# A change to a kernel

A Trainium2 kernel in Tile for eight cores. Each change is traced through the code before it is run; then its result is given, and at the end why.

## The inputs

From the reference program:

~~~python
D_MODEL = 1024
BATCH = 1
SEQ = 256
DEPTH = 1
D_MIX = D_MODEL
MOBA_HEADS = 8
MOBA_HEAD_DIM = 64
MOBA_WIDTH = MOBA_HEADS * MOBA_HEAD_DIM
MOBA_BLOCK = 256
MOBA_TOPK = 3
MOBA_QCHUNK = 128
ROPE_THETA = 500000.0
ROPE_DIM = MOBA_HEAD_DIM // 4
DN_HEADS = 4
DN_KEY_DIM = 128
DN_VAL_DIM = 128
DN_QK_WIDTH = DN_HEADS * DN_KEY_DIM
DN_WIDTH = DN_HEADS * DN_VAL_DIM
DN_CONV = 4
DN_CONV_CH = 2 * DN_QK_WIDTH + DN_WIDTH
DN_CHUNK = 64
IN_SPLITS = (MOBA_WIDTH, MOBA_WIDTH, MOBA_WIDTH, MOBA_WIDTH,
             DN_QK_WIDTH, DN_QK_WIDTH, DN_WIDTH, DN_WIDTH, DN_HEADS, DN_HEADS)
D_IN = sum(IN_SPLITS)
NORM_EPS = 1e-6
NEG_INF = -1e30
kernel_name = "hymba_moba_gated_deltanet_layer"
_drawn_inputs = setup_float32
def setup_float32(seed: int = 0) -> dict:
    key = jax.random.key(0)
    ks = jax.random.split(key, 12)
    f32 = jnp.float32
    nrm = lambda k_, shape: jax.random.normal(k_, shape, f32)
    x = nrm(ks[0], (BATCH, SEQ, D_MODEL))
    c = nrm(ks[1], (BATCH, D_MODEL))
    ada_w = nrm(ks[2], (DEPTH, D_MODEL, 3 * D_MODEL)) * (0.5 * D_MODEL ** -0.5)
    ada_b = 0.01 * nrm(ks[3], (DEPTH, 3 * D_MODEL))
    pre_norm_w = 1.0 + 0.02 * nrm(ks[4], (DEPTH, D_MODEL))
    post_norm_w = 1.0 + 0.02 * nrm(ks[5], (DEPTH, D_MODEL))
    w_in = nrm(ks[6], (DEPTH, D_MODEL, D_IN)) * D_MODEL ** -0.5
    conv_w = nrm(ks[7], (DEPTH, DN_CONV, DN_CONV_CH)) * DN_CONV ** -0.5
    a_log = jnp.log(jax.random.uniform(ks[8], (DEPTH, DN_HEADS), f32, 1.0, 16.0))
    dt = jnp.exp(jax.random.uniform(ks[9], (DEPTH, DN_HEADS), f32, math.log(0.001), math.log(0.1)))
    dt_bias = dt + jnp.log(-jnp.expm1(-dt))
    dn_norm_w = 1.0 + 0.02 * nrm(ks[10], (DEPTH, DN_VAL_DIM))
    w_out = nrm(ks[11], (DEPTH, D_MIX, D_MODEL)) * D_MIX ** -0.5
    return {"x": x, "c": c, "ada_w": ada_w, "ada_b": ada_b, "pre_norm_w": pre_norm_w,
            "post_norm_w": post_norm_w, "w_in": w_in, "conv_w": conv_w, "a_log": a_log,
            "dt_bias": dt_bias, "dn_norm_w": dn_norm_w, "w_out": w_out}
def setup_float32(seed=0):
    import zlib
    import numpy as np
    out = dict(_drawn_inputs(seed))
    spreads = {}
    factors = {'ada_b': 4.716, 'pre_norm_w': 6.122, 'post_norm_w': 22.603, 'dn_norm_w': 27.97}
    for name, (base, spread) in spreads.items():
        noise = np.random.default_rng([zlib.crc32(name.encode()), seed]).standard_normal(out[name].shape)
        drawn = base * np.exp(spread * noise) if base else spread * noise
        out[name] = __import__('jax').numpy.asarray(drawn.astype(out[name].dtype))
    for name, factor in factors.items():
        out[name] = (out[name] * factor).astype(out[name].dtype)
    return out
def setup_inputs():
    return {k: jnp.asarray(v).astype(jnp.bfloat16) for k, v in setup_float32(0).items()}
~~~

## The kernel

This version passes the check below. Lines that stand in the diff are not repeated here, as marked.

~~~python
import numpy as np
import ml_dtypes
import concourse.bass as bass
from concourse import mybir
BF = mybir.dt.bfloat16
F32 = mybir.dt.float32
ACT = mybir.ActivationFunctionType
OP = mybir.AluOpType
AX = mybir.AxisListType
GROUPS = [list(range(8))]
NEG = -1e30
def input_shard_spec():
    eight = ("core_a", "core_b", "hbm")
    return {"c": (None, eight), "ada_w": (None, eight, None)}
def _consts():
    i = np.arange(128)
    r, c = i[:, None], i[None, :]
    ident = np.eye(128)
    upper = (r <= c).astype(np.float64)
    ones = np.ones((128, 128))
    same = (r // 16) == (c // 16)
    bd = same.astype(np.float64)
    m_u = np.where(r <= c, 0.0, NEG)
    m_s = np.where(r > c, 0.0, -NEG)
    m_in = (same & (r > c)).astype(np.float64)
    m_int = (same & (r < c)).astype(np.float64)
    m_off = (~same & (r > c)).astype(np.float64)
    m_caus = np.where(r >= c, 0.0, NEG)
    i16 = ((i[:, None] % 16) == np.arange(16)[None, :]).astype(np.float64)
    perm = np.zeros((128, 128))
    for base in (0, 64):
        for a in range(8):
            perm[base + a + 8, base + a] = 1.0
            perm[base + a, base + a + 8] = 1.0
    blk = ((r % 32) == (c % 32)).astype(np.float64)
    t = np.arange(256, dtype=np.float64)
    inv = np.power(500000.0, -np.arange(0, 16, 2, dtype=np.float64) / 16.0)
    ang = t[None, :] * inv[:, None]
    cos = np.ones((128, 256))
    sin = np.zeros((128, 256))
    for base in (0, 64):
        cos[base : base + 8] = np.cos(ang)
        cos[base + 8 : base + 16] = np.cos(ang)
        sin[base : base + 8] = -np.sin(ang)
        sin[base + 8 : base + 16] = np.sin(ang)
    a = np.concatenate([upper, upper, ones, ones, m_u, m_s, m_in, m_int, m_off, bd, i16], axis=1)
    b = np.concatenate([m_caus, perm, blk, cos, sin], axis=1)
    f = lambda z: z.astype(ml_dtypes.bfloat16)
    return f(ident), f(a), f(b)
def kernel(tc, ins, outs):
    nc = tc.nc
    out = outs[0]
    ci, ca, cbm = _consts()
    ci_d = nc.inline_tensor(ci, name="ci")
    ca_d = nc.inline_tensor(ca, name="ca")
    cb_d = nc.inline_tensor(cbm, name="cbm")
    PE, DVE, SC, GP = nc.tensor, nc.vector, nc.scalar, nc.gpsimd
    ld = nc.sync.dma_start
    with tc.sbuf_pool(name="sb", bufs=1) as sb, tc.psum_pool(name="ps", bufs=1) as psp, tc.manual_schedule():
        bk = [psp.tile([128, 512], F32, name=f"bank{i}") for i in range(8)]
        def st(shape, dt=BF, name=None):
            return sb.tile(list(shape), dt, name=name)
        def mm(o, l, r, a=True, z=True, **kw):
            PE.matmul(o, lhsT=l, rhs=r, start=a, stop=z, **kw)
        def coll(out_t):
# ... lines 66 to 74 stand in the diff
        ld(out=x_sb[:, 0, :], in_=xr[:, 0, :])
        ld(out=x_sb[:, 1, :], in_=xr[:, 1, :])
        Ic = st([128, 128], name="Ic")
        ld(out=Ic[:], in_=ci_d[:, :])
        I = Ic[:]
        pid = nc.sync.partition_id()
        par = pid % 2
        hd = pid // 2
        h128 = hd * 128
        wr = ins["w_in"][0, :, :].rearrange("(c p) n -> p c n", p=128)
        wg = st([128, 8, 5], name="wg")
        ld(out=wg[:], in_=wr[:, :, bass.ds(hd + 4096, 5)])
        A = st([128, 1296], name="A")
        ld(out=A[:, 0:768], in_=ca_d[:, 0:768])
        Bc = st([128, 896], name="Bc")
        w1 = st([128, 8, 384], name="w1")
        w2 = st([128, 8, 128], name="w2")
        w3 = st([128, 8, 192], name="w3")
        wo = st([128, 8, 1024], name="wo")
        xg = st([128, 256], name="xg")
        mhalf = st([128, 2], F32, name="mhalf")
        GP.memset(mhalf[:], -0.5)
        phalf = st([128, 2], F32, name="phalf")
        GP.memset(phalf[:], 0.5)
        epsx = st([128, 1], F32, name="epsx")
# ... lines 100 to 107 stand in the diff
        gh128 = ghd * 128
        dpar = DVE.partition_id() % 2
        rows = st([44, 128], name="rows")
        cw3 = ins["conv_w"][0, :, :].rearrange("t (g n) -> t g n", g=3)
# ... lines 112 to 117 stand in the diff
        M_U, M_S = A[:, 512:640], A[:, 640:768]
        M_IN, M_INT, M_OFF, BD = A[:, 768:896], A[:, 896:1024], A[:, 1024:1152], A[:, 1152:1280]
        I16 = A[:, 1280:1296]
        ONE1 = A[:, 256:257]
        M_CAUS, PERM, BLK = Bc[:, 0:128], Bc[:, 128:256], Bc[:, 256:384]
        COS, SIN = Bc[:, 384:640], Bc[:, 640:896]
        ec = st([128, 1], F32, name="ec")
        SC.activation(ec[:], c_sb[:], ACT.Exp, scale=-1.0)
        DVE.tensor_scalar(ec[:], ec[:], 1.0, None, OP.add)
        DVE.reciprocal(ec[:], ec[:])
        scb = st([128, 1], name="scb")
        DVE.tensor_tensor(scb[:], ec[:], c_sb[:], OP.mult)
        pmod = bk[4]
# ... lines 131 to 175 stand in the diff
                junk2[:], x_sb[:, t, 512:1024], 1.0, x_sb[:, t, 512:1024], OP.mult, OP.mult,
                accum_out=ssx[:, 2 * t + 1 : 2 * t + 2],
            )
        def xadd(t):
            DVE.tensor_tensor(lnx[:, t : t + 1], ssx[:, 2 * t : 2 * t + 1], ssx[:, 2 * t + 1 : 2 * t + 2], OP.add)
        def xln(t):
            l1 = lnx[:, t : t + 1]
            SC.activation(l1, l1, ACT.Ln, scale=1.0 / 1024, bias=epsx[:])
            SC.activation(rsx[:, t : t + 1], l1, ACT.Exp, scale=-0.5)
        def xdg(t):
            DVE.tensor_scalar(dgx[:, t, :], I, rsx[:, t : t + 1], None, OP.mult)
# ... lines 187 to 196 stand in the diff
        xadd(1)
# ... lines 198 to 213 stand in the diff
        hT = st([128, 8, 256], name="hT")
        pg = bk[5]
        pk, pv, pq = bk[6][:, 0:256], bk[7][:, 0:256], bk[7][:, 256:512]
        for c in range(8):
            src = bk[c // 2][:, 256 * (c % 2) : 256 * (c % 2) + 256]
            sc, sh = msum[:, 8 + c : 9 + c], msum[:, c : c + 1]
            if c % 2 == 0:
                DVE.tensor_scalar(hT[:, c, :], src, sc, sh, OP.mult, OP.add)
            else:
                SC.activation(hT[:, c, :], src, ACT.Identity, scale=sc, bias=sh)
            for t in range(2):
                mm(pg[:, 8 * t : 8 * t + 5], hT[:, c, 128 * t : 128 * t + 128], wg[:, c, :], c == 0 and t == 0, c == 7 and t == 1)
            mm(pk, w1[:, c, 0:128], hT[:, c, :], c == 0, c == 7)
        def proj_f(p, w, lo, c0=0, c1=8):
            for c in range(c0, c1):
                mm(p, w[:, c, lo : lo + 128], hT[:, c, :], c == 0, c == 7)
        def conv(o, j):
            for t in range(4):
# ... lines 232 to 239 stand in the diff
        au = st([128, 2], F32, name="au")
        DVE.scalar_tensor_tensor(au[:], u[:], -1.0, u[:], OP.mult, OP.max)
        beta = st([128, 2], F32, name="beta")
        SC.activation(beta[:], pgv[:, :, 0], ACT.Exp, scale=-1.0)
        SC.activation(au[:], au[:], ACT.Exp, scale=-1.0)
# ... lines 245 to 257 stand in the diff
        for i, gg in enumerate((gh, gl)):
            mm(pC[:, 0:1], UPP, gg[:, 0:1], i == 0, i == 1)
        for i, gg in enumerate((gh, gl)):
            mm(pC[:, 1:2], ONES, gg[:, 0:1], i == 0, False)
            mm(pC[:, 1:2], UPP, gg[:, 1:2], False, i == 1)
        gc = st([128, 4], F32, name="gc")
        DVE.tensor_copy(gc[:, 0:2], pC)
        DVE.tensor_scalar(gc[:, 2:4], gc[:, 0:2], -1.0, None, OP.mult)
        pG2, pG = bk[1], bk[0]
        for i, gg in enumerate((gh, gl)):
            mm(pG2[:, 0:384], gg[:, 0:1].to_broadcast([128, 128]), UU_1, i == 0, False)
            mm(pG2[:, 256:384], gg[:, 1:2].to_broadcast([128, 128]), UPP, False, False)
        mm(pG2[:, 0:128], I, M_S, False, False)
        mm(pG2[:, 256:384], I, M_S, False, True)
        for i, gg in enumerate((gh, gl)):
            mm(pG[:, 0:384], gg[:, 0:1].to_broadcast([128, 128]), UU1, i == 0, False)
            mm(pG[:, 128:384], gg[:, 1:2].to_broadcast([128, 128]), UU, False, False)
# ... lines 275 to 287 stand in the diff
        SC.activation(DSf[:, 0:128], pG2[:, 0:128], ACT.Exp, bias=gc[:, 0:1], scale=-1.0)
        SC.activation(DSf[:, 128:384], pG2[:, 128:384], ACT.Exp, bias=gc[:, 1:2], scale=-1.0)
        DT = st([128, 3, 128], name="DT")
        DTf = DT[:].rearrange("p a b -> p (a b)")
        SC.activation(DTf[:, 0:256], pG[:, 0:256], ACT.Exp, bias=gc[:, 2:3])
        SC.activation(DTf[:, 256:384], pG[:, 256:384], ACT.Exp, bias=gc[:, 3:4])
        bc2 = lambda m: m.unsqueeze(1).to_broadcast([128, 2, 128])
        DIN = st([128, 2, 128], name="DIN")
        DTIN = st([128, 2, 128], name="DTIN")
        DOFF = st([128, 2, 128], name="DOFF")
        pA = bk[2]
        k0, k1 = kT[:, 0:128], kT[:, 128:256]
        mm(pA[:, 0:128], k0, k0)
        mm(pA[:, 128:256], k1, k1)
        mm(pA[:, 256:384], k1, k0)
        ksq = st([128, 256], name="ksq")
        DVE.tensor_tensor(ksq[:], kT, kT, OP.mult)
# ... lines 305 to 316 stand in the diff
        T = st([128, 2, 128], name="T1")
        pAd = pA[:, 0:256].rearrange("p (a b) -> p a b", a=2)
        DVE.tensor_tensor(K[:], pAd, DIN[:], OP.mult)
        DVE.tensor_scalar(sk[:], pS, 4e-6, None, OP.add)
        ss = st([128, 2], F32, name="ss")
        DVE.reciprocal(ss[:], sk[:])
        DVE.tensor_tensor(DTIN[:], DT[:, 0::2, :], bc2(M_INT), OP.mult)
        DVE.scalar_tensor_tensor(ss[:], ss[:], -1.0, beta[:], OP.mult, OP.mult)
        s_ = lambda b: ss[:, b : b + 1]
        for b in range(2):
            DVE.scalar_tensor_tensor(T[:, b, :], pAd[:, b, :], s_(b), DTIN[:, b, :], OP.mult, OP.mult)
# ... lines 328 to 334 stand in the diff
            for b in range(2):
                mm(p[:, 256 + 128 * b : 384 + 128 * b], T[:, b, :], K[:, b, :])
            if wantT:
                for b in range(2):
                    mm(p[:, 128 * b : 128 * b + 128], K[:, b, :], T[:, b, :])
        def rt_mm(i, K, RT):
            p = RTp[i % 2]
            for b in range(2):
                mm(p[:, 16 * b : 16 * b + 16], K[:, b, :], RT(b))
            return p
        def rt_ev(p, RT, nm):
            r = st([128, 2, 16], name=nm)
            for b in range(2):
                DVE.scalar_tensor_tensor(r[:, b, :], p[:, 16 * b : 16 * b + 16], s_(b), RT(b), OP.mult, OP.add)
            return r
        def tk_ev(p, i):
            K = st([128, 2, 128], name=f"K{i}")
            T = st([128, 2, 128], name=f"T{i}")
            SC.copy(fl(K[:]), p[:, 256:512])
            DVE.tensor_scalar(T[:, 0, :], p[:, 0:128], s_(0), None, OP.mult)
            SC.activation(T[:, 1, :], p[:, 128:256], ACT.Copy, scale=s_(1))
# ... lines 356 to 388 stand in the diff
            DVE.tensor_tensor(
                MT[:, b, :].rearrange("p (a j) -> p a j", j=16),
                RT8[:, b, :].unsqueeze(1).to_broadcast([128, 8, 16]),
                BD.rearrange("p (a j) -> p a j", j=16),
                OP.mult,
            )
        for t in range(2):
            SC.activation(BKt[:, t, :], pV[:, 128 * t : 128 * t + 128], ACT.Copy, scale=bs[:, t : t + 1])
        def y_mm(p, T, Y, add):
            for lo, n, b in ((0, 128, 0), (128, 256, 1)):
                if add:
                    mm(p[:, lo : lo + n], I, Y[:, lo : lo + n], True, False)
                mm(p[:, lo : lo + n], T[:, b, :], Y[:, lo : lo + n], not add, True)
        def ev(i, p, py, wantK):
            NT = st([128, 2, 128], name=f"NT{i}")
            Y = st([128, 384], name=f"Y{i}")
            NK = None
            if wantK:
                NK = st([128, 2, 128], name=f"NK{i}")
                SC.copy(fl(NK[:]), p[:, 256:512])
            for b in range(2):
                DVE.tensor_scalar(NT[:, b, :], p[:, 128 * b : 128 * b + 128], s_(b), None, OP.mult)
            SC.copy(Y[:, 128:384], py[:, 128:384])
            DVE.tensor_copy(Y[:, 0:128], py[:, 0:128])
            return NT, NK, Y
        p = bk[1]
        for b in range(2):
            mm(p[:, 128 * b : 128 * b + 128], KO[:, b, :], MT[:, b, :])
# ... lines 417 to 445 stand in the diff
        h2, cc2 = coll(gall[:])
        pgt = bk[0][:, 400:408]
        for m in range(8):
            mm(pgt[:, m : m + 1], ada[:, 2048 + 128 * m : 2048 + 128 * m + 128], scb[:])
        gpart = st([128, 8], F32, name="gpart")
        DVE.tensor_copy(gpart[:], pgt)
        inc = cc2.remote_dma_broadcast_einops(gall[:], gpart[:], remote_sem=cc2.sems[0], repeat="R p f -> S p R f")
        cc2.wait_inc(cc2.sems[0], inc, acquire=[gall[:]])
        h2.__exit__(None, None, None)
        oall = st([128, 8, 32], name="oall")
        h3, cc3 = coll(oall[:])
        cf32 = st([128, 256], F32, name="cf32")
        GP.tensor_copy(cf32[:, 0:128], I)
        GP.tensor_copy(cf32[:, 128:256], BLK)
        IF, BLKF = cf32[:, 0:128], cf32[:, 128:256]
        dnw = st([128, 64], name="dnw")
        GP.dma_start(out=dnw[:], in_=ins["dn_norm_w"][:, bass.ds(gpar * 64, 64)].to_broadcast([128, 64]))
        pnw = st([128, 256], name="pnw")
        for g in range(4):
            GP.dma_start(
                out=pnw[32 * g : 32 * g + 32, :],
                in_=ins["post_norm_w"][:, 256 * g : 256 * g + 256].to_broadcast([32, 256]),
            )
        p = bk[1]
# ... lines 470 to 479 stand in the diff
        mm(p[:, 128:256], Y4[:, 256:384], I, True, False)
# ... lines 481 to 506 stand in the diff
        mm(po[0][:, 0:128], PT[:, 0:128], U1[:])
        mm(po[1][:, 0:128], PT[:, 128:256], U1[:], True, False)
# ... lines 509 to 569 stand in the diff
        pgb = bk[2]
        gv = gsum[:].rearrange("p (g u) -> p u g", u=2)
        grep = st([128, 2, 4, 32], F32, name="grep")
# ... lines 573 to 578 stand in the diff
        for r in range(8):
            for g4 in range(4):
                mm(
                    py[32 * g4 : 32 * g4 + 32, 0:256], oall[:, r, :], wo[:, r, 256 * g4 : 256 * g4 + 256],
                    r == 0, r == 7, tile_position=(0, 32 * g4),
                )
        ysq = st([128, 1], F32, name="ysq")
        jy = st([128, 256], F32, name="jy")
        SC.activation(jy[:], py[:, 0:256], ACT.Square, accum_out=ysq[:])
        pys = bk[3]
        mm(pys[:, 0:1], BLKF, ysq[:])
        ry = st([128, 1], F32, name="ry")
        SC.activation(ry[:], pys[:, 0:1], ACT.Ln, scale=1.0 / 1024, bias=epsx[:])
        SC.activation(ry[:], ry[:], ACT.Exp, scale=-0.5)
        yg = st([128, 256], F32, name="yg")
        DVE.tensor_tensor(yg[:], py[:, 0:256], gp[:], OP.mult)
        fin = st([128, 256], name="fin")
        od = out[0, :, :].rearrange("(r t) n -> t r n", t=32)
        DVE.scalar_tensor_tensor(fin[:], yg[:], ry[:], xg[:], OP.mult, OP.add)
        incs = []
        for hf in range(2):
            s64 = slice(64 * hf, 64 * hf + 64)
            incs.append(
                cc4.remote_dma_broadcast_einops(
                    fall[s64], fin[s64, :], remote_sem=cc4.sems[hf], repeat="R p f -> S p R f"
                )
            )
        for hf in range(2):
            s64 = slice(64 * hf, 64 * hf + 64)
            cc4.wait_inc(cc4.sems[hf], incs[hf], acquire=[fall[s64]])
            for g in (2 * hf, 2 * hf + 1):
                e = nc.sync if g % 2 == 0 else SC
                e.dma_start(out=od[:, :, 256 * g : 256 * g + 256], in_=fall[32 * g : 32 * g + 32, :, :])
        h4.__exit__(None, None, None)
~~~

## The check

Each version is built for the chip and then run in the instruction-level simulator with its race detector on. The run must end, and the outputs must be finite and agree with the reference within bounds. A version can fail by a data race, a semaphore race, a deadlock, NaN or inf, wrong values, a read of memory that it has not written, or a refusal by the build. The simulator fills memory that was never written with NaN and refuses most reads of bytes that still belong to an earlier tile. Tile gives a tile its slot at its first write; tiles of one tag take their slots in the order in which the code first writes them, while other ready work may be reordered; a deadlock over slots is found when the kernel is built.

## Change 1, to the kernel above

~~~diff
--- before.py
+++ after.py
@@ -66,9 +66,10 @@
             h = tc.collective(replica_groups=GROUPS, shared_outs=[out_t], sems=1)
             return h, h.__enter__()
         ada = st([128, 3072], name="ada")
-        ld(out=ada[:, 0:2048], in_=ins["ada_w"][0, :, 0:2048])
+        ld(out=ada[:, 0:1024], in_=ins["ada_w"][0, :, 0:1024])
         c_sb = st([128, 1], name="c_sb")
         SC.dma_start(out=c_sb[:], in_=ins["c"][0, :].rearrange("(p o) -> p o", o=1))
+        ld(out=ada[:, 1024:2048], in_=ins["ada_w"][0, :, 1024:2048])
         SC.preload_act_table_set("natural_log_exp_and_others")
         x_sb = st([128, 2, 1024], name="x_sb")
         xr = ins["x"][0, :, :].rearrange("(t p) d -> p t d", p=128)
@@ -100,8 +101,6 @@
         GP.memset(epsx[:], 1e-6)
         pad = st([128, 3, 259], name="pad")
         GP.memset(pad[:, :, 0:3], 0.0)
-        mall = st([128, 8, 16], F32, name="mall")
-        h1, cc1 = coll(mall[:])
         gpid = GP.partition_id()
         gpar = gpid % 2
         ghd = gpid // 2
@@ -112,6 +111,11 @@
         GP.dma_start(out=rows[0:12, :], in_=cw3[:, :, bass.ds(gh128, 128)])
         GP.dma_start(out=rows[12:36, :], in_=ins["ada_b"][0, :].rearrange("(m p) -> m p", p=128))
         GP.dma_start(out=rows[36:44, :], in_=ins["pre_norm_w"][0, :].rearrange("(m p) -> m p", p=128))
+        adt = st([128, 2], name="adt")
+        GP.dma_start(out=adt[:, 0:1], in_=ins["a_log"][:, bass.ds(ghd, 1)].to_broadcast([128, 1]))
+        GP.dma_start(out=adt[:, 1:2], in_=ins["dt_bias"][:, bass.ds(ghd, 1)].to_broadcast([128, 1]))
+        mall = st([128, 8, 16], F32, name="mall")
+        h1, cc1 = coll(mall[:])
         UPP, UU1, UU = A[:, 128:256], A[:, 128:512], A[:, 0:256]
         UU_1 = A[:, 0:384]
         ONES = A[:, 256:384]
@@ -131,45 +135,12 @@
         for m in range(16):
             mm(pmod[:, m : m + 1], ada[:, 128 * m : 128 * m + 128], scb[:])
         mpart = st([128, 16], F32, name="mpart")
-        hold = DVE.tensor_copy(mpart[:], pmod[:, 0:16])
-        def warm(b, n):
-            for _ in range(n):
-                mm(b[:], ada[:, 0:128], ada[:, 0:512])
-        warm(bk[7], 5)
-        inc = cc1.remote_dma_broadcast_einops(mall[:], mpart[:], remote_sem=cc1.sems[0], repeat="R p f -> S p R f")
-        first = ld(out=w1[:, 0:4, 0:128], in_=wr[:, 0:4, bass.ds(h128 + 2560, 128)])
-        tc.add_manual_dep(
-            first.ins, hold.ins.name,
-            mybir.DependencyInfo(mybir.DependencyClass.Sync, mybir.DependencyReason.DATA), reason="order",
-        )
-        ld(out=w1[:, 4:8, 0:128], in_=wr[:, 4:8, bass.ds(h128 + 2560, 128)])
-        ld(out=w1[:, :, 256:384], in_=wr[:, :, bass.ds(h128 + 3072, 128)])
-        ld(out=A[:, 768:1296], in_=ca_d[:, 768:1296])
-        ld(out=w1[:, :, 128:256], in_=wr[:, :, bass.ds(h128 + 2048, 128)])
-        ld(out=w3[:, :, 0:64], in_=wr[:, :, bass.ds(pid * 64 + 1024, 64)])
-        ld(out=w3[:, :, 64:128], in_=wr[:, :, bass.ds(pid * 64 + 1536, 64)])
-        ld(out=w3[:, :, 128:192], in_=wr[:, :, bass.ds(pid * 64 + 3584, 64)])
-        ld(out=w2[:, :, 0:64], in_=wr[:, :, bass.ds(pid * 64, 64)])
-        ld(out=w2[:, :, 64:128], in_=wr[:, :, bass.ds(pid * 64 + 512, 64)])
-        ld(out=Bc[:], in_=cb_d[:, :])
-        ld(out=ada[:, 2048:3072], in_=ins["ada_w"][0, :, 2048:3072])
-        wsrc = ins["w_out"][0, :, :].rearrange("(s r p) n -> s p r n", s=2, p=64)
-        ld(out=wo[0:64, :, :], in_=wsrc[0])
-        ld(out=wo[64:128, :, :], in_=wsrc[1])
-        for g in range(4):
-            ld(out=xg[32 * g : 32 * g + 32, :], in_=ins["x"][0, bass.ds(pid * 32, 32), 256 * g : 256 * g + 256])
-        adt = st([128, 2], name="adt")
-        GP.dma_start(out=adt[:, 0:1], in_=ins["a_log"][:, bass.ds(ghd, 1)].to_broadcast([128, 1]))
-        GP.dma_start(out=adt[:, 1:2], in_=ins["dt_bias"][:, bass.ds(ghd, 1)].to_broadcast([128, 1]))
         ssx = st([128, 4], F32, name="ssx")
         junk = st([128, 512], F32, name="junk")
         junk2 = st([128, 512], F32, name="junk2")
         rsx = st([128, 2], F32, name="rsx")
         lnx = st([128, 2], F32, name="lnx")
         dgx = st([128, 2, 128], name="dgx")
-        prow = bk[4][:, 64:108]
-        mm(prow, rows[:], I[0:44, 0:44])
-        pc = st([128, 44], F32, name="pc")
         def xsq(t):
             SC.activation(junk[:], x_sb[:, t, 0:512], ACT.Square, accum_out=ssx[:, 2 * t : 2 * t + 1])
             DVE.scalar_tensor_tensor(
@@ -187,10 +158,40 @@
             for c in range(8):
                 o = 256 * (c % 2) + 128 * t
                 mm(bk[c // 2][:, o : o + 128], x_sb[:, t, 128 * c : 128 * c + 128], dgx[:, t, :])
+        xsq(0)
+        hold = DVE.tensor_copy(mpart[:], pmod[:, 0:16])
+        def warm(b, n):
+            for _ in range(n):
+                mm(b[:], ada[:, 0:128], ada[:, 0:512])
+        warm(bk[7], 5)
+        inc = cc1.remote_dma_broadcast_einops(mall[:], mpart[:], remote_sem=cc1.sems[0], repeat="R p f -> S p R f")
+        first = ld(out=w1[:, 0:4, 0:128], in_=wr[:, 0:4, bass.ds(h128 + 2560, 128)])
+        tc.add_manual_dep(
+            first.ins, hold.ins.name,
+            mybir.DependencyInfo(mybir.DependencyClass.Sync, mybir.DependencyReason.DATA), reason="order",
+        )
+        ld(out=w1[:, 4:8, 0:128], in_=wr[:, 4:8, bass.ds(h128 + 2560, 128)])
+        ld(out=w1[:, :, 256:384], in_=wr[:, :, bass.ds(h128 + 3072, 128)])
+        ld(out=A[:, 768:1296], in_=ca_d[:, 768:1296])
+        ld(out=w2[:, :, 0:64], in_=wr[:, :, bass.ds(pid * 64, 64)])
+        ld(out=w2[:, :, 64:128], in_=wr[:, :, bass.ds(pid * 64 + 512, 64)])
+        ld(out=Bc[:], in_=cb_d[:, :])
+        ld(out=w1[:, :, 128:256], in_=wr[:, :, bass.ds(h128 + 2048, 128)])
+        ld(out=w3[:, :, 0:64], in_=wr[:, :, bass.ds(pid * 64 + 1024, 64)])
+        ld(out=w3[:, :, 64:128], in_=wr[:, :, bass.ds(pid * 64 + 1536, 64)])
+        ld(out=w3[:, :, 128:192], in_=wr[:, :, bass.ds(pid * 64 + 3584, 64)])
+        ld(out=ada[:, 2048:3072], in_=ins["ada_w"][0, :, 2048:3072])
+        wsrc = ins["w_out"][0, :, :].rearrange("(s r p) n -> s p r n", s=2, p=64)
+        ld(out=wo[0:64, :, :], in_=wsrc[0])
+        ld(out=wo[64:128, :, :], in_=wsrc[1])
+        for g in range(4):
+            ld(out=xg[32 * g : 32 * g + 32, :], in_=ins["x"][0, bass.ds(pid * 32, 32), 256 * g : 256 * g + 256])
         cc1.wait_inc(cc1.sems[0], inc, acquire=[mall[:]])
         h1.__exit__(None, None, None)
         msum = st([128, 16], F32, name="msum")
-        xsq(0)
+        prow = bk[4][:, 64:108]
+        mm(prow, rows[:], I[0:44, 0:44])
+        pc = st([128, 44], F32, name="pc")
         xadd(0)
         xsq(1)
         xln(0)
@@ -198,16 +199,12 @@
         xdg(0)
         xln(1)
         DVE.tensor_copy(pc[:], prow)
+        xdg(1)
         DVE.tensor_reduce(msum[:], mall[:].rearrange("p r f -> p f r"), AX.X, OP.add)
         DVE.tensor_tensor(msum[:], msum[:], pc[:, 12:28], OP.add)
-        xdg(1)
         DVE.scalar_tensor_tensor(msum[:, 8:16], msum[:, 8:16], 1.0, pc[:, 36:44], OP.add, OP.mult)
-        ea = st([128, 1], F32, name="ea")
-        SC.activation(ea[:], adt[:, 0:1], ACT.Exp)
-        dtf = st([128, 1], F32, name="dtf")
-        DVE.tensor_copy(dtf[:], adt[:, 1:2])
         dgw = st([128, 12, 128], name="dgw")
-        for g3 in (1, 2, 0):
+        for g3 in (1, 2):
             for t in range(4):
                 j = 3 * t + g3
                 GP.tensor_scalar(dgw[:, j, :], I, pc[:, j : j + 1], None, OP.mult)
@@ -232,8 +229,12 @@
                 mm(o, dgw[:, 3 * t + [2, 1, 0][j], :], pad[:, j, t : t + 256], t == 0, t == 3)
         proj_f(pv, w1, 256)
         SC.copy(pad[:, 1, 3:259], pk)
-        ck, cv, cq = bk[4][:, 0:256], bk[6][:, 0:256], bk[0][:, 0:256]
+        ck, cv, cq = bk[4][:, 0:256], bk[6][:, 0:256], bk[7][:, 0:256]
         conv(ck, 1)
+        ea = st([128, 1], F32, name="ea")
+        SC.activation(ea[:], adt[:, 0:1], ACT.Exp)
+        dtf = st([128, 1], F32, name="dtf")
+        DVE.tensor_copy(dtf[:], adt[:, 1:2])
         pgv = pg[:, 0:16].rearrange("p (t f) -> p t f", t=2)
         u = st([128, 2], F32, name="u")
         DVE.tensor_scalar(u[:], pgv[:, :, 4], dtf[:], None, OP.add)
@@ -245,13 +246,15 @@
         SC.activation(au[:], au[:], ACT.Ln, bias=1.0)
         SC.preload_act_table_set("exp_and_others")
         g = st([128, 2], F32, name="g")
-        DVE.tensor_copy(pad[:, 0, 3:259], pv)
+        for t in range(4):
+            DVE.tensor_scalar(dgw[:, 3 * t, :], I, pc[:, 3 * t : 3 * t + 1], None, OP.mult)
         DVE.scalar_tensor_tensor(g[:], u[:], 0.0, au[:], OP.max, OP.add)
         DVE.tensor_scalar(g[:], g[:], ea[:], -1.0, OP.mult, OP.mult)
         gh = st([128, 2], name="gh")
         gl = st([128, 2], name="gl")
         DVE.tensor_copy(gh[:], g[:])
         DVE.tensor_tensor(gl[:], g[:], gh[:], OP.subtract)
+        DVE.tensor_copy(pad[:, 0, 3:259], pv)
         DVE.tensor_scalar(beta[:], beta[:], 1.0, None, OP.add)
         DVE.reciprocal(beta[:], beta[:])
         pC = bk[5][:, 16:18]
@@ -275,13 +278,14 @@
         mm(pG[:, 0:128], I, M_U, False, False)
         mm(pG[:, 256:384], I, M_U, False, True)
         conv(cv, 0)
+        pm = bk[5][:, 256:512]
+        proj_f(pm, w2, 0)
         th = [st([128, 256], F32, name=f"th{j}") for j in range(3)]
         act = st([128, 3, 256], name="act")
         vT, kT, qT = act[:, 0, :], act[:, 1, :], act[:, 2, :]
         def silu2(j, c):
             SC.activation(th[j][:], c, ACT.Tanh, scale=0.5)
             DVE.scalar_tensor_tensor(act[:, j, :], th[j][:], 1.0, c, OP.add, OP.mult)
-        proj_f(pq, w1, 128)
         silu2(1, ck)
         DS = st([128, 3, 128], name="DS")
         DSf = DS[:].rearrange("p a b -> p (a b)")
@@ -305,12 +309,20 @@
         pS = bk[3][:, 64:66]
         for t in range(2):
             mm(pS[:, t : t + 1], ksq[:, 128 * t : 128 * t + 128], ONE1)
+        qk = st([128, 256], name="qk")
+        SC.copy(qk[:], pm)
         SC.activation(th[0][:], cv, ACT.Tanh, scale=0.5)
-        ptm = bk[5][:, 0:384]
+        rt = st([128, 256], name="rt")
+        qc = st([128, 256], name="qc")
+        mq = st([64, 256], name="mq")
+        mk = st([64, 256], name="mk")
+        proj_f(pq, w1, 128)
+        prm = bk[5][:, 0:256]
+        mm(prm, PERM, qk[:])
+        ptm = bk[0][:, 0:384]
         def proj_t(t, c0=0, c1=8):
             for c in range(c0, c1):
                 mm(ptm[:, 192 * t : 192 * t + 192], hT[:, c, 128 * t : 128 * t + 128], w3[:, c, :], c == 0, c == 7)
-        proj_t(0)
         DVE.tensor_tensor(DIN[:], DS[:, 0::2, :], bc2(M_IN), OP.mult)
         sk = st([128, 2], F32, name="sk")
         K = st([128, 2, 128], name="K1")
@@ -328,7 +340,8 @@
         bs = st([128, 2], F32, name="bs")
         GP.tensor_scalar(bs[:], sk[:], 0.25, None, OP.mult)
         GP.tensor_tensor(bs[:], bs[:], phalf[:], OP.pow)
-        GP.tensor_tensor(DOFF[:], DS[:, 0::2, :], bc2(M_OFF), OP.mult)
+        GP.tensor_tensor(qc[:], qk[:], COS, OP.mult)
+        DVE.tensor_tensor(rt[:], prm, SIN, OP.mult)
         fl = lambda z: z.rearrange("p a b -> p (a b)")
         RTp = [bk[3][:, 0:32], bk[3][:, 32:64]]
         def tk_mm(p, T, K, wantT=True):
@@ -356,33 +369,51 @@
             return T, K
         tk_mm(bk[4], T, K)
         pr = rt_mm(1, K, lambda b: I16)
-        proj_t(1, 0, 4)
+        T2, K2 = tk_ev(bk[4], 2)
         SC.copy(pad[:, 2, 3:259], pq)
-        T2, K2 = tk_ev(bk[4], 2)
         RT1 = rt_ev(pr, lambda b: I16, "RT1")
-        DVE.scalar_tensor_tensor(vT, th[0][:], 1.0, cv, OP.add, OP.mult)
+        DVE.tensor_tensor(mq[:], qc[0:64, :], rt[0:64, :], OP.add)
+        DVE.tensor_tensor(mk[:], qc[64:128, :], rt[64:128, :], OP.add)
         tk_mm(bk[1], T2, K2)
         pr = rt_mm(2, K2, lambda b: RT1[:, b, :])
-        conv(cq, 2)
+        og = st([128, 2, 128], name="og")
+        P = st([128, 384], name="P")
+        mx = st([128, 2], F32, name="mx")
+        sm = st([128, 2], F32, name="sm")
+        sp = bk[5]
+        for t in range(2):
+            lo, n = 128 * t, 128 * (t + 1)
+            mm(sp[:, lo : lo + n], mq[:, 128 * t : 128 * t + 128], mk[:, 0:n], True, False)
+            mm(sp[:, lo + n - 128 : lo + n], I, M_CAUS, False, True)
         T4, K4 = tk_ev(bk[1], 4)
         RT2 = rt_ev(pr, lambda b: RT1[:, b, :], "RT2")
         KO = st([128, 2, 128], name="KO")
         BKt = st([128, 3, 128], name="BKt")
+        DVE.tensor_tensor(DOFF[:], DS[:, 0::2, :], bc2(M_OFF), OP.mult)
         DVE.tensor_tensor(KO[:], pAd, DOFF[:], OP.mult)
+        DVE.scalar_tensor_tensor(vT, th[0][:], 1.0, cv, OP.add, OP.mult)
         tk_mm(bk[4], T4, K4, False)
         pr = rt_mm(3, K4, lambda b: RT2[:, b, :])
         pV = bk[6][:, 0:256]
         for t in range(2):
             mm(pV[:, 128 * t : 128 * t + 128], vT[:, 128 * t : 128 * t + 128], I)
-        proj_t(1, 4, 8)
+        conv(cq, 2)
         K8 = st([128, 2, 128], name="K8")
         SC.copy(fl(K8[:]), bk[4][:, 256:512])
         RT4 = rt_ev(pr, lambda b: RT2[:, b, :], "RT4")
-        SC.activation(th[2][:], cq, ACT.Tanh, scale=0.5)
+        for t in range(2):
+            lo, n = 128 * t, 128 * (t + 1)
+            DVE.tensor_reduce(mx[:, t : t + 1], sp[:, lo : lo + n], AX.X, OP.max)
+        DVE.tensor_scalar(mx[:], mx[:], -0.125, None, OP.mult)
+        for t in range(2):
+            lo, n = 128 * t, 128 * (t + 1)
+            SC.activation(
+                P[:, lo : lo + n], sp[:, lo : lo + n], ACT.Exp, bias=mx[:, t : t + 1], scale=0.125,
+                accum_out=sm[:, t : t + 1],
+            )
         DVE.tensor_tensor(BKt[:, 2, :], pA[:, 256:384], DS[:, 1, :], OP.mult)
         pr = rt_mm(4, K8, lambda b: RT4[:, b, :])
-        pm = bk[7][:, 0:256]
-        proj_f(pm, w2, 0, 0, 4)
+        proj_t(0)
         RT8 = rt_ev(pr, lambda b: RT4[:, b, :], "RT8")
         MT = st([128, 2, 128], name="MT")
         for b in range(2):
@@ -417,29 +448,25 @@
         for b in range(2):
             mm(p[:, 256 + 128 * b : 384 + 128 * b], MT[:, b, :], KO[:, b, :])
         y_mm(bk[4], MT, fl(BKt[:]), False)
-        proj_f(pm, w2, 0, 4, 8)
+        proj_t(1)
         NT, NK, Y = ev(1, p, bk[4], True)
         ptv = ptm.rearrange("p (t f) -> p t f", t=2)
         gz = st([128, 2, 128], name="gz")
         mvs = st([128, 2, 64], name="mvs")
         thg = st([128, 2, 128], F32, name="thg")
-        SC.activation(thg[:], ptv[:, :, 64:192], ACT.Tanh, scale=0.5)
+        SC.activation(th[2][:], cq, ACT.Tanh, scale=0.5)
         DVE.scalar_tensor_tensor(qT, th[2][:], 1.0, cq, OP.add, OP.mult)
         tk_mm(bk[2], NT, NK)
         y_mm(bk[3], NT, Y, True)
-        pP = bk[0][:, 0:384]
-        mm(pP[:, 0:256], k0, qT)
-        mm(pP[:, 256:384], k1, qT[:, 128:256])
+        pPT = bk[6]
+        for j in range(3):
+            mm(pPT[:, 128 * j : 128 * j + 128], P[:, 128 * j : 128 * j + 128], I)
         NT2, NK2, Y2 = ev(2, bk[2], bk[3], True)
-        qk = st([128, 256], name="qk")
-        SC.copy(qk[:], pm)
-        pr = bk[6][:, 256:512]
-        mm(pr, PERM, qk[:])
-        rt = st([128, 256], name="rt")
-        qc = st([128, 256], name="qc")
-        GP.tensor_tensor(qc[:], qk[:], COS, OP.mult)
+        PmT = st([128, 384], name="PmT")
+        DVE.tensor_copy(PmT[:], pPT[:, 0:384])
         qsq = st([128, 256], name="qsq")
         GP.tensor_tensor(qsq[:], qT, qT, OP.mult)
+        SC.activation(thg[:], ptv[:, :, 64:192], ACT.Tanh, scale=0.5)
         DVE.tensor_copy(mvs[:], ptv[:, :, 0:64])
         DVE.scalar_tensor_tensor(gz[:], thg[:], 1.0, ptv[:, :, 64:192], OP.add, OP.mult)
         gall = st([128, 8, 8], F32, name="gall")
@@ -470,10 +497,12 @@
         for b in range(2):
             mm(p[:, 128 * b : 128 * b + 128], NK2[:, b, :], NT2[:, b, :])
         y_mm(bk[4], NT2, Y2, True)
+        pP = bk[7][:, 0:384]
+        mm(pP[:, 0:256], k0, qT)
+        mm(pP[:, 256:384], k1, qT[:, 128:256])
         NT4, _, Y4 = ev(3, p, bk[4], False)
-        DVE.tensor_tensor(rt[:], pr, SIN, OP.mult)
-        mq = st([64, 256], name="mq")
-        mk = st([64, 256], name="mk")
+        GP.tensor_scalar(dnw[:], dnw[:], -0.5, None, OP.mult)
+        GP.tensor_tensor(gz[:, :, 64:128], gz[:, :, 64:128], dnw[:].unsqueeze(1).to_broadcast([128, 2, 64]), OP.mult)
         p = bk[2]
         mm(p[:, 0:128], I, Y4[:, 0:128], True, False)
         mm(p[:, 0:128], NT4[:, 0, :], Y4[:, 0:128], False, True)
@@ -481,26 +510,24 @@
         mm(p[:, 128:256], Y4[:, 256:384], NT4[:, 1, :], False, True)
         mm(p[:, 256:384], I, Y4[:, 128:256], True, False)
         mm(p[:, 256:384], NT4[:, 1, :], Y4[:, 128:256], False, True)
-        DVE.tensor_tensor(mq[:], qc[0:64, :], rt[0:64, :], OP.add)
-        DVE.tensor_tensor(mk[:], qc[64:128, :], rt[64:128, :], OP.add)
         U1 = st([128, 128], name="U1")
         ZY = st([128, 256], name="ZY")
         PT = st([128, 384], name="PT")
         SC.copy(ZY[:], p[:, 128:384])
         DVE.tensor_scalar(U1[:], p[:, 0:128], s_(0), None, OP.mult)
         DVE.tensor_tensor(PT[:], pP, DTf, OP.mult)
-        og = st([128, 2, 128], name="og")
-        P = st([128, 384], name="P")
-        mx = st([128, 2], F32, name="mx")
-        sm = st([128, 2], F32, name="sm")
-        sp = bk[7]
         pS2 = bk[6][:, 0:2]
         for t in range(2):
             mm(pS2[:, t : t + 1], qsq[:, 128 * t : 128 * t + 128], ONE1)
-        for t in range(2):
-            lo, n = 128 * t, 128 * (t + 1)
-            mm(sp[:, lo : lo + n], mq[:, 128 * t : 128 * t + 128], mk[:, 0:n], True, False)
-            mm(sp[:, lo + n - 128 : lo + n], I, M_CAUS, False, True)
+        pom = bk[0]
+        for t in range(2):
+            for j in range(t + 1):
+                mm(
+                    pom[:, 64 * t : 64 * t + 64], PmT[:, 128 * (t + j) : 128 * (t + j) + 128], mvs[:, j, :],
+                    j == 0, j == t,
+                )
+        DVE.tensor_scalar(sm[:], sm[:], 2.0, None, OP.mult)
+        DVE.reciprocal(sm[:], sm[:])
         mm(bk[3][:, 0:128], I, ZY[:, 128:256], True, False)
         mm(bk[3][:, 0:128], ZY[:, 0:128], U1[:], False, True)
         po = [bk[4], bk[1]]
@@ -509,61 +536,14 @@
         U2 = st([128, 128], name="U2")
         DVE.tensor_scalar(U2[:], bk[3][:, 0:128], s_(1), None, OP.mult)
         mm(po[1][:, 0:128], PT[:, 256:384], U2[:], False, True)
+        for t in range(2):
+            DVE.scalar_tensor_tensor(
+                og[:, t, 0:64], pom[:, 64 * t : 64 * t + 64], sm[:, t : t + 1], gz[:, t, 0:64], OP.mult, OP.mult
+            )
         fo = st([128, 2], F32, name="fo")
         jk = st([128, 128], F32, name="jk")
         eo = st([128, 2], F32, name="eo")
-        for t in range(2):
-            lo, n = 128 * t, 128 * (t + 1)
-            DVE.tensor_reduce(mx[:, t : t + 1], sp[:, lo : lo + n], AX.X, OP.max)
-        DVE.tensor_scalar(mx[:], mx[:], -0.125, None, OP.mult)
         DVE.tensor_scalar(eo[:], pS2, 4e-6, 1.28e-4, OP.add, OP.mult)
-        SC.preload_act_table_set("natural_log_exp_and_others")
-        for t in range(2):
-            SC.activation(jk[:], po[t][:, 0:128], ACT.Square, accum_out=fo[:, t : t + 1])
-        for t in range(2):
-            lo, n = 128 * t, 128 * (t + 1)
-            SC.activation(
-                P[:, lo : lo + n], sp[:, lo : lo + n], ACT.Exp, bias=mx[:, t : t + 1], scale=0.125,
-                accum_out=sm[:, t : t + 1],
-            )
-        for t in range(2):
-            SC.activation(fo[:, t : t + 1], fo[:, t : t + 1], ACT.Ln, scale=1.0 / 128, bias=eo[:, t : t + 1])
-        SC.activation(fo[:], fo[:], ACT.Exp, scale=-0.5)
-        DVE.scalar_tensor_tensor(
-            gz[:, :, 64:128], gz[:, :, 64:128], -0.5, dnw[:].unsqueeze(1).to_broadcast([128, 2, 64]), OP.mult, OP.mult
-        )
-        pPT = bk[0]
-        for j in range(3):
-            mm(pPT[:, 128 * j : 128 * j + 128], P[:, 128 * j : 128 * j + 128], I)
-        PmT = st([128, 384], name="PmT")
-        DVE.tensor_copy(PmT[:], pPT[:, 0:384])
-        for t in range(2):
-            DVE.scalar_tensor_tensor(
-                og[:, t, 64:128], po[t][:, bass.ds(dpar * 64, 64)], fo[:, t : t + 1], gz[:, t, 64:128], OP.mult, OP.mult
-            )
-        DVE.tensor_scalar(sm[:], sm[:], 2.0, None, OP.mult)
-        DVE.reciprocal(sm[:], sm[:])
-        pom = bk[7]
-        pOT = bk[6]
-        payload = st([128, 8, 32], name="payload")
-        for t in range(2):
-            for j in range(t + 1):
-                mm(
-                    pom[:, 64 * t : 64 * t + 64], PmT[:, 128 * (t + j) : 128 * (t + j) + 128], mvs[:, j, :],
-                    j == 0, j == t,
-                )
-        for t in range(2):
-            DVE.scalar_tensor_tensor(
-                og[:, t, 0:64], pom[:, 64 * t : 64 * t + 64], sm[:, t : t + 1], gz[:, t, 0:64], OP.mult, OP.mult
-            )
-            mm(pOT[:, 128 * t : 128 * t + 128], og[:, t, :], I)
-        DVE.tensor_copy(payload[:].rearrange("p a b -> p (a b)"), pOT[:, 0:256])
-        inc = cc3.remote_dma_broadcast_einops(oall[:], payload[:], remote_sem=cc3.sems[0], rearrange="R p S f -> S p R f")
-        cc3.wait_inc(cc3.sems[0], inc, acquire=[oall[:]])
-        h3.__exit__(None, None, None)
-        fall = st([128, 8, 256], name="fall")
-        h4 = tc.collective(replica_groups=GROUPS, shared_outs=[fall[:]], sems=2)
-        cc4 = h4.__enter__()
         gsum = st([128, 8], F32, name="gsum")
         DVE.tensor_reduce(gsum[:], gall[:].rearrange("p r f -> p f r"), AX.X, OP.add)
         DVE.tensor_tensor(gsum[:], gsum[:], pc[:, 28:36], OP.add)
@@ -573,6 +553,27 @@
         for uu in range(2):
             DVE.tensor_copy(grep[:, uu, :, :], gv[:, uu, :].unsqueeze(2).to_broadcast([128, 4, 32]))
             mm(pgb[:, 128 * uu : 128 * uu + 128], grep[:, uu, :, :].rearrange("p a b -> p (a b)"), IF)
+        SC.preload_act_table_set("natural_log_exp_and_others")
+        for t in range(2):
+            SC.activation(jk[:], po[t][:, 0:128], ACT.Square, accum_out=fo[:, t : t + 1])
+        for t in range(2):
+            SC.activation(fo[:, t : t + 1], fo[:, t : t + 1], ACT.Ln, scale=1.0 / 128, bias=eo[:, t : t + 1])
+        SC.activation(fo[:], fo[:], ACT.Exp, scale=-0.5)
+        for t in range(2):
+            DVE.scalar_tensor_tensor(
+                og[:, t, 64:128], po[t][:, bass.ds(dpar * 64, 64)], fo[:, t : t + 1], gz[:, t, 64:128], OP.mult, OP.mult
+            )
+        pOT = bk[6]
+        payload = st([128, 8, 32], name="payload")
+        for t in range(2):
+            mm(pOT[:, 128 * t : 128 * t + 128], og[:, t, :], I)
+        DVE.tensor_copy(payload[:].rearrange("p a b -> p (a b)"), pOT[:, 0:256])
+        inc = cc3.remote_dma_broadcast_einops(oall[:], payload[:], remote_sem=cc3.sems[0], rearrange="R p S f -> S p R f")
+        cc3.wait_inc(cc3.sems[0], inc, acquire=[oall[:]])
+        h3.__exit__(None, None, None)
+        fall = st([128, 8, 256], name="fall")
+        h4 = tc.collective(replica_groups=GROUPS, shared_outs=[fall[:]], sems=2)
+        cc4 = h4.__enter__()
         gp = st([128, 256], F32, name="gp")
         DVE.tensor_tensor(gp[:], pgb[:, 0:256], pnw[:], OP.mult)
         py = bk[5]
~~~

### Trace

1. Inventory, in diff order.
- Loads: the `ada` load is split at column 1024, with the `c_sb` load between. The `adt` loads move before `coll(mall[:])`.
- Front: the `prow`/`pc` block, `xsq(0)`, `hold`, `warm(bk[7], 5)`, the first broadcast and the weight loads are reordered.
- `xdg(1)` moves ahead of the `msum` reduction. `dgw` on GP covers g3 = 1, 2 only, and DVE writes indices 3t.
- `cq` goes from bank 0 to bank 7 columns 0:256. `ea`/`dtf` move after `conv(ck, 1)`. The `pad[:, 0]` copy moves later.
- `pm` goes to bank 5 256:512, `prm` (was `pr`) to bank 5 0:256, `ptm` to bank 0 0:384, `sp` to bank 5, `pPT` to bank 6, `pP` to bank 7 0:384, `pom` to bank 0.
- `DOFF` moves from GP to DVE. The attention scores, softmax and P transposes move early. The `dnw`/`gz` product moves to GP. The gate block (`gsum`, `grep`, `pgb`) moves before the Ln table preload.

2. Front loads. `pmod` matmuls read `ada[:, 0:2048]`: m = 0 reads 0:128, m = 7 reads 896:1024 (first load), m = 8 starts at 1024 (second), m = 15 ends at 2048. Both halves have a writer. `warm` reads `ada[:, 0:512]`, inside the first half.

3. Does `xsq(0)` run before its names exist? `ssx`, `junk`, `junk2`, `lnx`, `rsx`, `dgx` and the helper functions all stand above the new `xsq(0)`. `hold` still precedes `first` and `add_manual_dep`. `cc1` exists at the broadcast, because `h1, cc1 = coll(mall[:])` now stands after the `adt` loads but ahead of the `pmod` matmuls. The wait and `h1.__exit__` keep their order: broadcast, `wait_inc`, exit, then the `mall` read by `msum`.

4. Bank 4: `prow` is columns 64:108, `pmod` 0:16. The `prow` matmul clears the written bits of the bank, not data; `pmod` holds 16 finished single-matmul groups and was already read by `hold`. `pc` is copied after the `prow` matmul and before `msum` adds `pc[:, 12:28]`. The `rows` loads precede it. `conv(ck, 1)` takes bank 4 0:256 after that copy.

5. `xdg(t)` contains the diagonal scaling and eight matmuls into banks 0 to 3. `xdg(0)` follows `xln(0)`; `xdg(1)` follows `xln(1)`. For c = 0, t = 0 the target is bank 0 0:128; c = 7, t = 1 gives bank 3 384:512. The `hT` evacuations follow both.

6. `dgw` coverage. GP writes j = 1, 4, 7, 10 and 2, 5, 8, 11; DVE writes 0, 3, 6, 9. `conv(ck, 1)` uses 3t+1, `conv(cv, 0)` 3t+2, `conv(cq, 2)` 3t+0. The DVE writes stand well before `conv(cq, 2)`, so all twelve are written under the index read.

7. `ea`, `dtf`: `u` reads `dtf` after its new place and `g` reads `ea` later. The Exp for `ea` comes before `SC.preload_act_table_set("exp_and_others")`, while the set holding exp and ln is active. The `pad[:, 0]` copy of `pv` still precedes `conv(cv, 0)`.

8. Bank 5 history: `pg` 0:16, `pC` 16:18, `pm` 256:512, `prm` 0:256, `sp` 0:384, `py` 0:256. Does a start for `pm` break an open group? `pC` has its last matmul with stop before the `pG2` block, and `pg` ended at c = 7, t = 1, so no group is open. `prm` overwrites `pg`/`pC` after `u`, `beta` and `gc` were taken from them. `sp` overwrites `prm` and part of `pm`: its operands `mq`, `mk` need `rt` (reads `prm`) and `qc` (from `qk`, which reads `pm`). Data dependence alone closes the overwrite.

9. `sp` accumulation: t = 0 starts 0:128, adds the mask to 0:128; t = 1 starts 128:384, adds the mask to 256:384. The second start clears the bank's bits, yet group 0 needs no further add. The reductions use the same ranges. `py` comes after the P exponentials.

10. Bank 7: `pv` 0:256 finished; `pq` starts in 256:512, then is copied to `pad[:, 2]`. `conv(cq, 2)` writes 0:256 after the copies of `pv` and `pq`. `pP` overwrites 0:384 only with `qT` as operand; `qT` comes from `DVE.scalar_tensor_tensor(qT, th[2][:], 1.0, cq, ...)`, and that instruction needs the tanh of `cq`. Both readers of `cq` therefore finish before `pP`. `PT` then reads `pP`; no later write to bank 7 is printed.

11. Bank 0: `pG` is read by the two `DTf` activations before `proj_t(0)`. `proj_t(0)` and `proj_t(1)` each run c = 0 to 7 without a break, so the start at column 192 clears no open partial sum. `pgt` at 400:408 follows both. Could `pom` (0:128) overwrite `ptm` before the gate reads it? `mvs`, `thg` and `gz` read `ptv` before `pom` in code; tracked write-after-read dependences hold the PE. Simultaneous bank access by PE and DVE or ACT would raise a collision, as the Trainium skill's PSUM page says; all these views belong to one tracked bank tile, so Tile orders them.

12. Bank 6: `pk`, `cv`, `pV`, `pPT`, `pS2`, `pOT`. `pV` needs `vT`, which reads `cv`. `BKt` activations read `pV` before `pPT` writes 0:384. `PmT` copies before `pS2`, `eo` reads `pS2` before `pOT`. `PmT` blocks 0, 128, 256 match (t, j) = (0,0), (1,0), (1,1).

13. Moved operands. `M_CAUS`, `PERM`, `COS`, `SIN` come from the `Bc` load, issued above their use; `w2` likewise. `qc` on GP reads SBUF only, and `rt` on DVE has one PSUM input. `mk` has both inputs at partition 64, the same quadrant. `DOFF` on DVE is written just before `KO` reads it.

14. GP gate product: `dnw` is loaded by DMA, scaled by -0.5 (exact in bf16), then multiplied into `gz[:, :, 64:128]`, SBUF throughout and 128 partitions. `gz` was written by DVE earlier; `og[:, t, 64:128]` reads after. The factor -0.5 is applied once, since the old instruction is removed.

15. Softmax scale: `sm` gets both accumulator columns before doubling and reciprocal, and `og[:, t, 0:64]` uses it after. The P exponentials and both tanh passes lie between the two table preloads, in the exp set, which has exp and tanh. Square, Ln and Exp follow the second preload.

16. Gate block: `pgb` in bank 2 follows `U1` and `ZY`, the readers of that bank, and precedes `gp`. `gall` was waited on earlier by `cc2.wait_inc`; `pnw` is loaded. `cc3` and `cc4` keep their order.

17. Can engines wait in a circle? Every moved consumer stands after its producer in code, and each queue follows code order, so waits point backwards. No new tile is added, so space does not grow.

18. Forecast: no fault was found. The riskiest new access is `pP` over `cq` in bank 7, closed by `mm(pP[:, 0:256], k0, qT)` needing `qT`, which itself reads `cq`. The version should pass.

Verdict before the run: it passes the check (chance of passing: 88 in 100).

### Result

The version passed the check.

## Why change 1 passed

A near version read memory that it had not written, or went out of bounds:

~~~text
concourse.bass_interp.WorkerFailure: Worker process crashed during simulation: 1 (exit code 1), 2 (exit code 1), 3 (exit code 1), 4 (exit code 1), 5 (exit code 1), 6 (exit code 1), 7 (exit code 1), 8 (exit code 1)
Worker 1 raised RuntimeError: Attempt to read data for sbuf tensor mx_441 (id: 72) accessed memory that's uninitialized
(The other workers' errors are in this exception's `raised`, and on stderr.)
~~~

From that version to this one:

~~~diff
--- before.py
+++ after.py
@@ -404,4 +404,8 @@
         for t in range(2):
             lo, n = 128 * t, 128 * (t + 1)
+            DVE.tensor_reduce(mx[:, t : t + 1], sp[:, lo : lo + n], AX.X, OP.max)
+        DVE.tensor_scalar(mx[:], mx[:], -0.125, None, OP.mult)
+        for t in range(2):
+            lo, n = 128 * t, 128 * (t + 1)
             SC.activation(
                 P[:, lo : lo + n], sp[:, lo : lo + n], ACT.Exp, bias=mx[:, t : t + 1], scale=0.125,
@@ -409,8 +413,4 @@
             )
         DVE.tensor_tensor(BKt[:, 2, :], pA[:, 256:384], DS[:, 1, :], OP.mult)
-        for t in range(2):
-            lo, n = 128 * t, 128 * (t + 1)
-            DVE.tensor_reduce(mx[:, t : t + 1], sp[:, lo : lo + n], AX.X, OP.max)
-        DVE.tensor_scalar(mx[:], mx[:], -0.125, None, OP.mult)
         pr = rt_mm(4, K8, lambda b: RT4[:, b, :])
         proj_t(0)
~~~

It holds because each moved block still follows the writes it reads. The easiest place to break was the early softmax. The Exp that fills `P` takes `bias=mx[:, t : t + 1]`. In this version that line stands after `DVE.tensor_reduce(mx[:, t : t + 1], sp[:, lo : lo + n], AX.X, OP.max)` for both columns and after the scaling `DVE.tensor_scalar(mx[:], mx[:], -0.125, None, OP.mult)`.

The near version differs only there: the reduce loop and the scaling stood below the Exp loop, after the `BKt[:, 2, :]` product. The Exp then reads a tile that no instruction has written. Its message names that tile: `mx_441` "accessed memory that's uninitialized". The message does not print the reading instruction; the Exp is the likely reader, as the first use of `mx` there in code order.

The rule comes from the check, and the message shows it for `mx`: most reads of never-written bytes are an error. Tracking cannot supply a write that comes later in the code than the read.

In bank 7, `pP` over `cq` is held by its operand `qT`, computed from `cq`.

On a chip. No chip run of this version is shown, and a pass in the simulator leaves that open.

The trace in hindsight. Correct outcome, with the closest risk left uncovered: steps 9 and 15 follow the ranges and `sm`, but none traces `mx` from its reduce and scaling to the bias of the Exp. Only the general sentence of step 17 covers it.

Step 10 decided the `cq`/`pP` reuse soundly.

Step 15, "both tanh passes", miscounts: four Tanh activations lie between the two preloads, for `th[1]`, `th[0]`, `th[2]` and `thg`.

Step 16, "`gall` was waited on earlier by `cc2.wait_inc`", is false: that call executes nothing, and the `gsum` reduction, a later reader of the acquired `gall[:]`, carries the wait.

The pass settles for the simulator the doubts about bank reuse and deadlock.

To carry over. When a softmax block is moved earlier in a hand-ordered kernel, trace every operand of the moved activation, its bias included, to a write that stands earlier in the code; data tracking does not order a read after a write that comes below it.
